# A change to a kernel

A Trainium2 kernel in raw Bass. Each change is traced through the code before it is run; then its result is given, and at the end why.

## The inputs

From the reference program:

~~~python
D_MODEL = 1024
BATCH = 1
SEQ = 512
DEPTH = 2
CHUNK = 64
Q_BLOCK = 128
DSA_Q_BLOCK = 64
ROPE_THETA = 10000.0
HEAD_DIM = 64
LN_EPS = 1e-5
DIFF_HEADS = 4
DIFF_V_DIM = 2 * HEAD_DIM
DSA_HEADS = 8
IDX_HEADS = 4
DSA_TOPK_MAX = 256
IDX_W_SCALE = (IDX_HEADS * HEAD_DIM) ** -0.5
FOX_HEADS = 8
N_BRANCH = 3
BRANCH_WIDTH = 512
N_EXPERTS = 32
N_GROUPS = 4
EXPERTS_PER_GROUP = N_EXPERTS // N_GROUPS
TOP_K = 2
D_EXPERT = 512
MOE_BLOCK = 128
DEEPNORM_ALPHA = (2 * DEPTH) ** 0.25
DEEPNORM_BETA = (8 * DEPTH) ** -0.25
DIFF_QK_WIDTH = DIFF_HEADS * 2 * HEAD_DIM
DIFF_V_WIDTH = DIFF_HEADS * DIFF_V_DIM
DSA_WIDTH = DSA_HEADS * HEAD_DIM
IDX_Q_WIDTH = IDX_HEADS * HEAD_DIM
FOX_WIDTH = FOX_HEADS * HEAD_DIM
IN_SPLITS = (DIFF_QK_WIDTH, DIFF_QK_WIDTH, DIFF_V_WIDTH,
             DSA_WIDTH, DSA_WIDTH, DSA_WIDTH,
             IDX_Q_WIDTH, HEAD_DIM, IDX_HEADS,
             FOX_WIDTH, FOX_WIDTH, FOX_WIDTH, FOX_HEADS,
             N_BRANCH * D_MODEL)
def setup_inputs(seed: int = 0) -> dict:
    key = jax.random.key(seed)
    ks = jax.random.split(key, 20)
    def nrm(k, shape, scale):
        return jax.random.normal(k, shape, jnp.float32) * scale
    x = nrm(ks[0], (BATCH, SEQ, D_MODEL), 1.0)
    offset = jax.random.randint(ks[1], (BATCH, 1), 0, SEQ, dtype=jnp.int32)
    positions = offset + jnp.arange(SEQ, dtype=jnp.int32)[None, :]
    return {
        'x': x,
        'positions': positions,
        'ln_in_g': 1.0 + nrm(ks[2], (D_MODEL,), 0.02),
        'ln_in_b': nrm(ks[3], (D_MODEL,), 0.02),
        'w_in': nrm(ks[4], (DEPTH, D_MODEL, IN_WIDTH), D_MODEL ** -0.5),
        'b_forget': 3.0 + nrm(ks[5], (DEPTH, FOX_HEADS), 0.5),
        'diff_lam': nrm(ks[6], (DEPTH, 4, HEAD_DIM), 0.1),
        'diff_norm_g': 1.0 + nrm(ks[7], (DEPTH, DIFF_V_DIM), 0.02),
        'w_br': nrm(ks[8], (DEPTH, N_BRANCH, BRANCH_WIDTH, D_MODEL),
                    BRANCH_WIDTH ** -0.5 * DEEPNORM_BETA),
        'w_o': nrm(ks[9], (DEPTH, D_MODEL, D_MODEL), D_MODEL ** -0.5 * DEEPNORM_BETA),
        'ln1_g': 1.0 + nrm(ks[10], (DEPTH, D_MODEL), 0.02),
        'ln1_b': nrm(ks[11], (DEPTH, D_MODEL), 0.02),
        'w_router': nrm(ks[12], (D_MODEL, N_EXPERTS), D_MODEL ** -0.5),
        'b_router': nrm(ks[13], (N_EXPERTS,), 0.01),
        'w_gate': nrm(ks[14], (DEPTH, N_EXPERTS, D_MODEL, D_EXPERT), D_MODEL ** -0.5),
        'w_up': nrm(ks[15], (DEPTH, N_EXPERTS, D_MODEL, D_EXPERT), D_MODEL ** -0.5),
        'w_down': nrm(ks[16], (DEPTH, N_EXPERTS, D_EXPERT, D_MODEL),
                      D_EXPERT ** -0.5 * DEEPNORM_BETA),
        'ln2_g': 1.0 + nrm(ks[17], (DEPTH, D_MODEL), 0.02),
        'ln2_b': nrm(ks[18], (DEPTH, D_MODEL), 0.02),
    }
def setup_inputs(seed=0):
    import zlib
    import numpy as np
    out = dict(_drawn_inputs(seed))
    spreads = {}
    factors = {'diff_norm_g': 3.552}
    for name, (base, spread) in spreads.items():
        noise = np.random.default_rng([zlib.crc32(name.encode()), seed]).standard_normal(out[name].shape)
        drawn = base * np.exp(spread * noise) if base else spread * noise
        out[name] = __import__('jax').numpy.asarray(drawn.astype(out[name].dtype))
    for name, factor in factors.items():
        out[name] = (out[name] * factor).astype(out[name].dtype)
    return out
~~~

## The kernel

This version passes the check below. Parts that the changes do not touch are left out, as marked.

~~~python
import math
from contextlib import ExitStack
import numpy as np
import concourse.bass as bass
from concourse import mybir
ALU = mybir.AluOpType
ACT = mybir.ActivationFunctionType
AX = mybir.AxisListType
F32 = mybir.dt.float32
BF16 = mybir.dt.bfloat16
I32 = mybir.dt.int32
F32R = mybir.dt.float32r
U32 = mybir.dt.uint32
P = 128
T = 512
NT = T // P
D = 1024
KD = D // P
DEPTH = 2
assert DEPTH == 2
HD = 64
# ... lines 22 to 24 left out
SCALE = HD ** -0.5
# ... lines 26 to 33 left out
BW = 512
KB = BW // P
IDX_H = 4
W_IN = 8012
COL = dict(dq=0, dk=512, dv=1024, sq=1536, sk=2048, sv=2560, iq=3072, ik=3328, iw=3392,
           fq=3396, fk=3908, fv=4420, ff=4932, g=4940)
# ... lines 40 to 49 left out
NTURN = NEXP // EPT
# ... lines 51 to 61 left out
    def __init__(self, book, name, sem, turns=NTURN):
        self.book, self.sem, self.turns = book, sem, turns
# ... lines 64 to 66 left out
        book.live[name] = self.n
    def tick(self, key=None, by=1):
        s = self.book.scope
        self.n[s] += by
        if key is not None:
            self.marks[key] = (s, self.n[s])
        return by
# ... lines 74 to 87 left out
    def at(self, key, l=0, i=NTURN - 1):
        s, n = self.marks.get(key, ("pre", 0))
        return self.value(s, n, l, i)
# ... lines 91 to 96 left out
        self.totals, self.marks, self.live, self.where, self.scope = {}, {}, {}, {}, "pre"
# ... lines 98 to 105 left out
        self.read = read
def trunk(nc, book, ins, out):
# ... lines 108 to 113 left out
    with ExitStack() as ctx:
        def sb(name, shape, dt=F32):
            return ctx.enter_context(nc.sbuf_tensor(name, shape, dt))
        def signal(name, turns=NTURN):
            return Signal(book, name, ctx.enter_context(nc.semaphore(name)), turns)
        ps = ctx.enter_context(nc.psum_tensor("ps", [P, 8, 512], F32))
        bank = [Bank(book, b, ps[:, b, :], ctx.enter_context(nc.semaphore(f"bank{b}_full")),
                     ctx.enter_context(nc.semaphore(f"bank{b}_read"))) for b in range(8)]
# ... lines 122 to 128 left out
        ring = sb("ring", [P, RING, PIECE])
# ... lines 130 to 144 left out
        br = sb("br", [P, NEXP])
        b_f = sb("b_f", [P, 1])
# ... lines 147 to 149 left out
        iw = sb("iw", [P, NT, IDX_H])
# ... lines 151 to 155 left out
        qT = scr[:, 0:2048].rearrange("p (b t) -> p b t", t=T)
# ... lines 157 to 169 left out
        wr = scr[:, 14336:14336 + KD * NEXP]
        relu = [scr[:, 14336:14848], scr[:, 14848:15360]]
        ffx, ffe = scr[0:8, 15360:15872], scr[0:8, 15872:16384]
        lamv = scr[:, 7680:7936].rearrange("p (a d) -> p a d", d=HD)
# ... lines 174 to 185 left out
        xT = [scr[:, 10240 + n * KD * C:10240 + (n + 1) * KD * C].rearrange("p (k c) -> p k c", c=C) for n in range(2)]
# ... lines 187 to 191 left out
        iwT = scr[0:IDX_H, 5120:5632]
# ... lines 193 to 237 left out
        small_land = signal("small_land")
# ... lines 239 to 241 left out
        hi_ready = signal("hi_ready")
        lo_ready = signal("lo_ready")
        unit_used = signal("unit_used")
        hT_hi_ready = signal("hT_hi_ready")
        wr_hi_ready = signal("wr_hi_ready")
        wr_ready = signal("wr_ready")
        dve_seq = signal("dve_seq")
        act_seq = signal("act_seq")
# ... lines 250 to 255 stand in the diff
        roped = signal("roped")
        turn_land = [signal(f"turn_land{n}") for n in range(2)]
        ffe_ready = signal("ffe_ready")
        ffl_ready = signal("ffl_ready")
        lam_prod = signal("lam_prod")
# ... lines 261 to 296 left out
        pieces = ["idx"]
        for b in BRANCHES:
            pieces += [b + "q", b + "k", b + "v", b + "g0", b + "g1", b + "br"]
        pieces += ["wo0", "wo1"]
        in_slot = {name: n % MRING for n, name in enumerate(pieces)}
        slots = [ring[:, s, :] for s in range(RING)]
# ... lines 303 to 316 stand in the diff
        def unit_part(part, name, q):
            k, c = raw_unit(name, q).shape[1:]
# ... lines 319 to 325 stand in the diff
                return ("g", name[0], 4 * int(name[2]) + q)
            return (name, q)
        def wait_unit_used(eng, name, q, l):
            key = unit_end(name, q)
            if key is None:
                eng.wait_ge(unit_used.sem, unit_used.at((name, q), l))
            else:
                b = book.where.get(key, 0)
                eng.wait_ge(bank[b].full.sem, bank[b].full.at(key, l))
        last_reader = {"wo0": ("m", NT - 1, 1), "wo1": ("m", NT - 1, 1)}
        for b in BRANCHES:
            last_reader[b + "br"] = ("br", b, KD - 1)
# ... lines 338 to 354 left out
        with nc.Block() as block:
            def over_load(sp, one, j, b):
# ... lines 357 to 359 left out
                for s, w in enumerate((w_gate, w_up, w_down)):
                    src = w[one, bass.ds(e, 1)].rearrange("o q p c -> p (o q c)")
# ... lines 362 to 382 left out
                book.scope = "tail"
                eng.reg_add(blocks_before[eng.engine], blocks_before[eng.engine], n_over)
            @block.sync
            def _(sp):
                book.scope = "pre"
# ... lines 388 to 395 stand in the diff
                    pos_land.sem, pos_land.tick("all", 16))
                sp.dma_start(cf[:, :], c_f32).then_inc(pos_land.sem, pos_land.tick("all", 16))
                sp.dma_start(h[:, :, :], x[0].rearrange("(t p) d -> p t d", p=P)).then_inc(
                    x_land.sem, x_land.tick("all", 16))
                for src, dst in ((c_bf16, cb[:, :]),
# ... lines 401 to 404 left out
                    sp.dma_start(dst, src).then_inc(const_land.sem, const_land.tick("all", 16))
                index_weights(slice(0, 1), "idx pre")
                count_blocks(sp)
                with sp.Fori(0, DEPTH) as l:
                    book.scope = "layer"
                    one = bass.ds(l, 1)
                    def multiplied(key, i=NTURN - 1):
                        b = book.where.get(key, 0)
                        sp.wait_ge(bank[b].full.sem, bank[b].full.at(key, l, i))
                        alone(sp)
                    def released(name):
                        if name in last_reader:
                            multiplied(last_reader[name])
                        else:
                            sp.wait_ge(lo_ready.sem, lo_ready.at((name, 3), l))
                            alone(sp)
                    for n, name in enumerate(pieces):
                        if name == "idx":
                            continue
                        s = in_slot[name]
                        if n == MRING:
                            sp.wait_ge(h_ready.sem, h_ready.start(l))
                            alone(sp)
                            for src, dst in (
                                    (b_forget[one, :].rearrange("o c -> c o"), b_f[FFT:FFT + 8, :]),
                                    (diff_lam[one].rearrange("o a d -> (o a d)").partition_broadcast(P),
                                     lamv[:, :, :].rearrange("p a d -> p (a d)")),
                                    (c_lam[one, :].rearrange("o c -> (o c)").partition_broadcast(P), laminit[:, :]),
                                    (diff_norm_g[one, :].rearrange("o c -> (o c)").partition_broadcast(P), norm_g[:, :])):
                                sp.dma_start(dst, src).then_inc(small_land.sem, small_land.tick("all", 16))
                        if n >= MRING:
                            released(pieces[n - MRING])
                        if name[1:] == "br":
                            parts = [(w_br[one, WBR[name[0]]].rearrange("o (k p) c -> p (o k) c", p=P), cols(s, KB))]
                        elif name[:2] == "wo":
                            r0 = int(name[2]) * BW
                            parts = [(w_o[one, r0:r0 + BW, :].rearrange("o (k p) c -> p (o k) c", p=P), cols(s, KB))]
                        else:
                            c = COL[name] if name in COL else COL["g"] + WBR[name[0]] * D + int(name[2]) * BW
                            parts = [(w_in[one, :, c:c + BW].rearrange("o (k p) c -> p (o k) c", p=P), cols(s))]
                        for src, dst in parts:
                            sp.dma_start(dst, src).then_inc(land[s].sem, land[s].tick(name, 16))
                    def expert_piece(n, key, e):
                        s, m = piece_slot(n), piece_of(n)[1]
                        src = (w_gate, w_up, w_down)[m][one, e].rearrange("o q p c -> p (o q c)")
# ... lines 450 to 453 left out
                    for n in range(XRING):
                        if n == 0:
                            multiplied(("o", "s", NSTEP - 1))
                        elif n == 1:
                            multiplied(("g", "s", KD - 1))
                        elif piece_slot(n) < MRING:
                            released([p_ for p_ in pieces if in_slot[p_] == piece_slot(n)][-1])
# ... lines 461 to 480 left out
                    overflow(sp, l, lambda j, b: over_load(sp, one, j, b))
# ... lines 482 to 489 left out
                    with sp.If(l < DEPTH - 1):
                        index_weights(slice(DEPTH - 1, DEPTH), "idx next")
# ... lines 492 to 501 left out
            def _(pe):
                mm = nc.tensor.matmul
                turn = {"pj": 0}
                def free(b, l=0, i=0):
                    pe.wait_ge(bank[b].read, bank[b].full.now(l, i))
                def filled(ins, b, key):
                    book.where[key] = b
                    ins.then_inc(bank[b].full.sem, bank[b].full.tick(key))
                def in_sbuf(b, key, l=0, i=NTURN - 1):
                    pe.wait_ge(bank[b].read, bank[b].full.at(key, l, i))
                def transpose_tile(key, t, l=0):
                    pe.wait_ge(h_ready.sem, h_ready.at((key, t), l))
                    for half in range(2):
                        b = 2 * (t % 2) + half
                        free(b, l)
                        for k in range(4):
                            kd = 4 * half + k
                            ins = nc.tensor.transpose(bank[b].t[:, k * P:(k + 1) * P],
                                                      h[:, t, kd * P:(kd + 1) * P], ident)
                        filled(ins, b, (key, t, half))
# ... lines 522 to 524 left out
                def split_product(out, a, b, first, last):
                    mm(out, a[0], b[1], start=first, stop=False)
                    mm(out, a[1], b[0], start=False, stop=False)
                    return mm(out, a[0], b[0], start=False, stop=last)
                def unit(name, q, l):
                    pe.wait_ge(lo_ready.sem, lo_ready.start(l) if unit_no[name, q] < 2 else lo_ready.at((name, q), l))
                    parts = [unit_part(part, name, q) for part in (w_hi, w_lo)]
                    return lambda k, c=slice(None): [part[:, k, c] for part in parts]
                def hT(k, c=slice(None)):
                    return hT_hi[:, k, c], hT_lo[:, k, c]
                def project(key, l, name, q, b=None):
                    if b is None:
                        b = turn["pj"] % 4
                        turn["pj"] += 1
                    w = unit(name, q, l)
                    free(b, l)
                    for k in range(KD):
                        ins = split_product(bank[b].t, w(k), hT(k), k == 0, k == KD - 1)
                    filled(ins, b, key)
                def projected(keys, l, name, first=0):
                    for n, key in enumerate(keys):
                        if n >= first:
                            project(key, l, name, n)
                def landed(name, l):
# ... lines 549 to 563 stand in the diff
                            pe.wait_ge(iwT_ready.sem, iwT_ready.at("iwT", l))
                            alone(pe)
                            free(6, l)
                            alone(pe)
                            for u in range(NT):
                                ins = nc.tensor.transpose(bank[6].t[:, u * IDX_H:(u + 1) * IDX_H], iwT[:, tok(u)],
                                                          ident[0:IDX_H, 0:IDX_H])
                            filled(ins, 6, "iw")
                        for hd in range(IDX_H):
                            free(hd, l)
                            rows = slice(HD * (hd % 2), HD * (hd % 2) + HD)
                            ins = mm(bank[hd].t[:, 0:width(t)], iqT[rows, hd // 2, tok(t)],
                                     ikT[rows, 0:width(t)], start=True, stop=True)
                            filled(ins, hd, ("logit", t, hd))
                    turn["pj"] = 0
# ... lines 579 to 585 stand in the diff
                    for q in range(4):
                        w = unit(name, q, l)
                        for t in range(NT):
                            b = (first + t) % 4
                            if q == 0:
                                free(b, l)
                            for k in range(2):
                                ins = split_product(bank[b].t, hT(2 * q + k, tok(t)), w(k), q + k == 0, q + k == 4)
# ... lines 594 to 597 left out
                def attention(br, l):
                    if br == "f":
                        pe.wait_ge(cum_ready.sem, cum_ready.at("cum", l))
                    else:
                        pe.wait_ge(roped.sem, roped.at((br + "k", KB - 1), l))
                    if br == "s":
                        pe.wait_ge(keep_ready.sem, keep_ready.at("keep", l))
                    for t in range(NT):
                        in_sbuf(book.where[(br + "v", t)], (br + "v", t), l)
                    def scores(n):
# ... lines 608 to 612 left out
                        for j in range(2):
                            rows = slice(HD * j, HD * j + HD)
                            mm(bank[2 * (n % 2) + j].t[:, 0:W], qT[rows, p, tok(t)], kT[rows, p, 0:W], start=True,
# ... lines 616 to 638 left out
                    def gate_half(n):
                        c, part = divmod(n, 2)
                        w = unit(br + "g" + str(c // 4), c % 4, l)
                        if part == 0:
                            free(6, l)
                        for k in range(part * KD // 2, (part + 1) * KD // 2):
                            ins = split_product(bank[6].t, w(k), hT(k), k == 0, k == KD - 1)
                        if part:
                            filled(ins, 6, ("g", br, c))
                    def values(n):
# ... lines 649 to 651 left out
                        if br == "d":
                            in_sbuf(pt_bank(br, 0), ("pt", br, n, 0), l)
# ... lines 654 to 656 left out
                        else:
                            for j in range(2):
                                in_sbuf(4 + j, ("pt", br, n, j), l)
                            for k in range(t + 1):
                                for j in range(2):
                                    ins = mm(bank[b].t[j * HD:(j + 1) * HD, 0:P],
                                             v[:, k, (2 * p + j) * HD:(2 * p + j + 1) * HD],
# ... lines 664 to 669 left out
                        filled(nc.tensor.transpose(bank[b].t[:, 0:P], onorm[n % 2], ident), b, ("on", n))
# ... lines 671 to 774 left out
                def expert_turn(l, i):
# ... lines 776 to 793 left out
                    def narrow(e):
# ... lines 795 to 797 left out
                        in_sbuf(3 + 2 * n, ("ht", e), l, i)
# ... lines 799 to 822 left out
                pe.wait_ge(const_land.sem, const_land.at("all"))
                transpose_h("ln0")
                pe.wait_ge(wr_ready.sem, wr_ready.at("wr"))
                for b in range(4, 8):
                    pe.sem_inc(bank[b].full.sem, bank[b].full.tick())
                    pe.sem_inc(bank[b].read, 1)
                pe.sem_inc(over_y.sem, over_y.tick())
                count_blocks(pe)
                with pe.Fori(0, DEPTH) as l:
                    book.scope = "layer"
                    for b in range(4):
                        pe.wait_ge(bank[b].read, bank[b].full.now(l))
# ... lines 835 to 848 left out
                    for b in range(8):
                        pe.wait_ge(bank[b].read, bank[b].full.now(l))
# ... lines 851 to 854 left out
            def _(act):
                rope_n = [0]
                split = [0]
                def filled(b, key, l=0, i=NTURN - 1):
                    act.wait_ge(bank[b].full.sem, bank[b].full.at(key, l, i))
                def in_sbuf(b, key, l=0, i=NTURN - 1):
                    act.wait_ge(bank[b].read, bank[b].full.at(key, l, i))
                def copy(dst, b, src, scale=1.0):
                    nc.scalar.activation(dst, src, ACT.Copy, scale=scale).then_inc(bank[b].read, 1)
                def take_hT(key, l=0, tiles=range(NT)):
                    for t in tiles:
                        for half in range(2):
                            b = 2 * (t % 2) + half
                            filled(b, (key, t, half), l)
                            nc.scalar.activation(hT_hi[:, 4 * half:4 * half + 4, tok(t)], bank[b].t.rearrange(
                                "p (k c) -> p k c", c=P), ACT.Copy).then_inc(hT_hi_ready.sem,
                                                                            hT_hi_ready.tick((key, t, half)))
                def split_to(last, l):
                    while split[0] <= unit_no[last]:
                        name, q = units[split[0]]
                        s = in_slot[name]
                        act.wait_ge(land[s].sem, land[s].start(l) if name == "idx" else land[s].at(name, l))
                        if split[0] >= 2:
                            wait_unit_used(act, *units[split[0] - 2], l)
                        nc.scalar.activation(unit_part(w_hi, name, q), raw_unit(name, q), ACT.Copy).then_inc(
                            hi_ready.sem, hi_ready.tick((name, q)))
                        split[0] += 1
                def split_first(when, l=0):
                    s = in_slot["idx"]
                    for q in range(2):
                        act.wait_ge(land[s].sem, land[s].at("idx " + when, l))
                        nc.scalar.activation(unit_part(w_hi, "idx", q), raw_unit("idx", q), ACT.Copy).then_inc(
                            hi_ready.sem, hi_ready.tick((when, q)))
                def take_z(key, l, scale=1.0, after=None):
                    r = rope_n[0]
                    rope_n[0] += 1
                    b = book.where.get(key, 0)
# ... lines 892 to 899 stand in the diff
                            turn_land[r % 2].sem, turn_land[r % 2].tick(r, 16))
                def plain(key, dst, l, sc):
                    b = book.where.get(key, 0)
                    filled(b, key, l)
                    copy(dst, b, bank[b].t, sc)
# ... lines 905 to 912 left out
                def take_projections(br, l):
                    if br != "f":
                        for c in (KD - 2, KD - 1):
                            before = BRANCHES[BRANCHES.index(br) - 1]
                            in_sbuf(c % 4, ("br", before, c), l)
                    for what in "qk":
                        for n in range(KB):
                            key = (br + what, n)
# ... lines 921 to 927 stand in the diff
                                if key == ("fq", 2):
                                    logarithm(l)
                            else:
                                take_z(key, l, sc)
                    split_to((br + "g0", 0), l)
                    for t in range(NT):
                        b = book.where.get((br + "v", t), 0)
                        filled(b, (br + "v", t), l)
                        copy(v[:, t, :], b, bank[b].t)
                    split_to((br + "g0", 1), l)
                def attention(br, l):
                    first = unit_no[br + "g0", 0]
                    for n in range(NSTEP + 4):
                        if n < NSTEP:
# ... lines 942 to 946 left out
                            for j in range(2):
                                b = 2 * (n % 2) + j
                                nc.scalar.activation(pbuf[:, n % 2, j, 0:W], bank[b].t[:, 0:W], ACT.Exp,
                                                     bias=neg_max[n % 2][:, j:j + 1],
                                                     accum_out=psum_row[n % 2][:, j:j + 1]).then_inc(bank[b].read, 1)
                        if 2 <= n < NSTEP + 2:
# ... lines 953 to 957 left out
                            copy(ptb[:, m % 2, 0:width(tile_of(m))], b, bank[b].t[:, 0:width(tile_of(m))])
                        if n < NSTEP and n % 2:
                            filled(6, ("g", br, n // 2), l)
                            copy(gate[:, n // 2, :], 6, bank[6].t)
                        if 3 <= n < NSTEP + 3:
# ... lines 963 to 968 left out
                            else:
                                copy(oT[:, m // NT, tok(tile_of(m))], b, bank[b].t[:, 0:P])
                        if br == "d" and n >= 4:
# ... lines 972 to 974 left out
                            copy(oT[:, m // NT, tok(tile_of(m))], b, bank[b].t[:, 0:P])
                        if n < NSTEP and n % 2:
                            split_to(units[first + min(n // 2 + 2, KD - 1)], l)
                def gates(br, l):
                    first = unit_no[br + "g0", 0]
                    in_sbuf(6, ("g", br, KD - 1), l)
                    alone(act)
                    for c in range(KD):
                        nc.scalar.activation(gate[:, c, :], gate[:, c, :], ACT.Sigmoid).then_inc(
                            gate_ready.sem, gate_ready.tick((br, c)))
                        if c in (1, 3):
                            split_to(units[min(first + KD + c // 2, len(units) - 1)], l)
# ... lines 987 to 990 left out
                act.wait_ge(const_land.sem, const_land.at("all"))
                nc.scalar.activation(wr_hi[:, 0:KD * NEXP], wr, ACT.Copy).then_inc(wr_hi_ready.sem, wr_hi_ready.tick("wr"))
                split_first("pre")
                take_hT("ln0")
                count_blocks(act)
                with act.Fori(0, DEPTH) as l:
                    book.scope = "layer"
                    rope_n[0] = 0
                    act.wait_ge(h_ready.sem, h_ready.start(l))
# ... lines 1000 to 1009 stand in the diff
                            filled(hd, ("logit", t, hd), l)
                            if m >= 2:
                                act.wait_ge(dve_seq.sem, dve_seq.at(("weighed", m - 2), l))
                            nc.scalar.activation(relu[m % 2][:, 0:width(t)], bank[hd].t[:, 0:width(t)],
                                                 ACT.Relu).then_inc(bank[hd].read, 1)
# ... lines 1015 to 1021 left out
                    nc.scalar.activation(affT, bank[4].t[0:NEXP, :], ACT.Sigmoid).then_inc(
                        bank[4].read, 1)
                    act.wait_ge(rows_written.sem, rows_written.at("all", l))
                    nc.scalar.activation(h[:, :, :], h[:, :, :], ACT.Copy, scale=ALPHA).then_inc(
                        h_scaled.sem, h_scaled.tick("h"))
                    with act.Fori(0, NTURN) as i:
# ... lines 1028 to 1034 left out
                        def y_out(e):
# ... lines 1036 to 1041 left out
                            copy(ysb[n], 6 + n, bank[6 + n].t)
# ... lines 1043 to 1053 left out
                    for t in range(NT // 2, NT):
                        act.wait_ge(got_land[t][0].sem, got_land[t][0].at("y", l))
                        nc.scalar.activation(got[t][0], got[t][0], ACT.Copy, scale=wts_keep[:, 0, t:t + 1]).then_inc(
# ... lines 1057 to 1062 left out
            def _(dve):
# ... lines 1064 to 1068 left out
                def filled(b, key, l=0, i=NTURN - 1):
                    dve.wait_ge(bank[b].full.sem, bank[b].full.at(key, l, i))
                def in_sbuf(b, key, l=0, i=NTURN - 1):
                    dve.wait_ge(bank[b].read, bank[b].full.at(key, l, i))
                def split_to(last, l):
                    while split[0] <= unit_no[last]:
                        name, q = units[split[0]]
                        dve.wait_ge(hi_ready.sem, hi_ready.at((name, q), l))
                        V.tensor_tensor(unit_part(w_lo, name, q), raw_unit(name, q),
                                        unit_part(w_hi, name, q).bitcast(F32), ALU.subtract).then_inc(
                            lo_ready.sem, lo_ready.tick((name, q)))
                        split[0] += 1
                def take_hT(key, t, l):
                    for half in range(2):
                        b = 2 * (t % 2) + half
                        dst = slice(4 * half, 4 * half + 4), tok(t)
                        dve.wait_ge(hT_hi_ready.sem, hT_hi_ready.at((key, t, half), l))
                        V.tensor_tensor(hT_lo[:, dst[0], dst[1]], bank[b].t.rearrange("p (k c) -> p k c", c=P),
                                        hT_hi[:, dst[0], dst[1]].bitcast(F32), ALU.subtract).then_inc(bank[b].read, 1)
                def split_first(when, l=0):
                    for q in range(2):
                        dve.wait_ge(hi_ready.sem, hi_ready.at((when, q), l))
                        V.tensor_tensor(unit_part(w_lo, "idx", q), raw_unit("idx", q),
                                        unit_part(w_hi, "idx", q).bitcast(F32), ALU.subtract).then_inc(
                            lo_ready.sem, lo_ready.tick((when, q)))
                def layer_norm(key, l, source):
                    def moments_of(t):
                        if key != "ln1":
                            source(t)
                        for half in range(2):
                            if key == "ln1":
                                source(t, half)
                            ins = V.bn_stats(stats[:, t, half, :], h[:, t, half * 512:(half + 1) * 512])
                            ins.then_inc(dve_seq.sem, dve_seq.tick())
                            if key == "ln1" and half == 0 and t:
# ... lines 1104 to 1109 left out
                        V.tensor_scalar(lameps[:, t:t + 1], moments[:, t, 1:2], EPS, None, ALU.add).then_inc(
                            moments_ready.sem, moments_ready.tick((key, t)))
                    def normalise(t):
# ... lines 1113 to 1117 left out
                        V.scalar_tensor_tensor(h[:, t, :], h[:, t, :], rstd[:, t:t + 1], ln_b,
                                               ALU.mult, ALU.add).then_inc(h_ready.sem, h_ready.tick((key, t)))
# ... lines 1120 to 1134 left out
                def rope(r, key, src_key, dst, l):
                    zb = book.where.get(src_key, 0)
                    in_sbuf(zb, src_key, l)
# ... lines 1138 to 1140 left out
                    V.tensor_tensor(dst, r1, r2, ALU.add).then_inc(roped.sem, roped.tick(("n", r)))
                    roped.marks[key] = roped.marks[("n", r)]
                    dve.wait_ge(roped.sem, roped.now(l))
                def index_scores(l):
                    m = 0
                    for t in range(1, NT):
                        W = width(t)
                        for hd in range(IDX_H):
                            in_sbuf(hd, ("logit", t, hd), l)
                            w1 = iw[:, t, hd:hd + 1]
                            if hd == 0:
                                ins = V.tensor_scalar(score[t], relu[m % 2][:, 0:W], w1, None, ALU.mult)
                            else:
                                ins = V.scalar_tensor_tensor(score[t], relu[m % 2][:, 0:W], w1, score[t], ALU.mult,
                                                             ALU.add)
                            link(ins, l, key=("weighed", m))
# ... lines 1157 to 1163 stand in the diff
                    dve.wait_ge(ffl_ready.sem, ffl_ready.at("ffl", l))
                    link(V.scalar_tensor_tensor(ffx, ffx, 0.0, ffe, ALU.min, ALU.subtract), l)
                    link(V.memset(c_parts, 0.0), l)
                    link(V.tensor_tensor_scan(cT, zeros[0:8, 0:1].to_broadcast([8, T]), ffx, 0.0, ALU.add, ALU.add), l)
                    rest = cT
# ... lines 1169 to 1192 left out
                def attention(br, l):
# ... lines 1194 to 1201 left out
                    def normalise(n):
# ... lines 1203 to 1206 left out
                        in_sbuf(b, ("score", br, n, 0), l)
                        in_sbuf(b + 1, ("score", br, n, 1), l)
                        link(V.reciprocal(r, psum_row[n % 2]), l)
                        if br == "d":
                            link(V.tensor_tensor(rcl[n % 2], r[:, 1:2], neg_lam, ALU.mult), l)
                            link(V.tensor_scalar(pb[1], pb[1], rcl[n % 2], None, ALU.mult), l)
                            V.scalar_tensor_tensor(pb[0], pb[0], r[:, 0:1], pb[1], ALU.mult, ALU.add).then_inc(
# ... lines 1214 to 1218 left out
                    def take_probs(n):
# ... lines 1220 to 1223 left out
                        V.tensor_copy(ptb[:, n % 2, 512:512 + W], bank[5].t[:, 0:W]).then_inc(bank[5].read, 1)
                    def head_norm(n):
# ... lines 1226 to 1228 left out
                        V.scalar_tensor_tensor(onorm[n % 2], bank[b].t[:, 0:P], rms[n % 2], norm_g[:, :], ALU.mult,
                                               ALU.mult).then_inc(bank[b].read, 1)
                    for n in range(NSTEP + 3):
# ... lines 1232 to 1239 left out
                        if 2 <= n < NSTEP and n % 2 == 0:
                            split_to(units[first + min(n // 2 + 1, KD - 1)], l)
                def gated_sum(br, l):
                    first = unit_no[br + "g0", 0]
                    for c in range(KD):
# ... lines 1245 to 1250 left out
                        V.tensor_tensor(dst, gate[:, c, :], bank[b].t, ALU.mult).then_inc(bank[b].read, 1)
                        in_sbuf(b, ("br", br, c), l)
                        if br != BRANCHES[0]:
                            V.tensor_tensor(yT[:, c, :], yT[:, c, :], prod, ALU.add).then_inc(
# ... lines 1255 to 1258 left out
                def mixer_rows(l):
                    def source(t, half):
# ... lines 1261 to 1263 left out
                        V.scalar_tensor_tensor(hh, hh, ALPHA, bank[b].t, ALU.mult, ALU.add).then_inc(
# ... lines 1265 to 1267 left out
                def route(l):
# ... lines 1269 to 1273 left out
                    V.tensor_copy(aff, bank[6].t[:, 0:P].rearrange("p (t e) -> p t e", e=NEXP)).then_inc(bank[6].read, 1)
# ... lines 1275 to 1307 left out
                    V.tensor_tensor(both, hot[:, 0], hot[:, 1], ALU.add).then_inc(hot_ready.sem, hot_ready.tick("hot"))
# ... lines 1309 to 1316 left out
                    V.tensor_scalar(ovc, bank[5].t[:, P:P + NEXP], -0.5 - 0.5 * C, 1.0 / C, ALU.add, ALU.mult).then_inc(
# ... lines 1318 to 1323 left out
                    L(V.tensor_scalar(quo, rank, 0.5 - 0.5 * C, 1.0 / C, ALU.add, ALU.mult))
                    L(V.tensor_scalar(quo, quo, MAGIC, None, ALU.add))
                    N(V.tensor_scalar(r8b, rank, float(C), None, ALU.is_ge))
                    N(V.tensor_scalar(quo, quo, MAGIC, None, ALU.subtract))
                    L(V.tensor_tensor_scan(cum, zeros[:, 0:NEXP], ovc, 0.0, ALU.add, ALU.add))
# ... lines 1329 to 1331 left out
                    L(V.tensor_reduce(bas, pick2, AX.X, ALU.add))
                    L(V.scalar_tensor_tensor(r8a, bas, float(NEXP - 1), quo, ALU.add, ALU.add))
                    L(V.tensor_tensor(r8a, r8a, eidf, ALU.subtract))
                    L(V.tensor_tensor(r8a, r8a, r8b, ALU.mult))
                    L(V.tensor_tensor(r8a, r8a, eidf, ALU.add))
                    L(V.scalar_tensor_tensor(slotf, quo, -float(C), rank, ALU.mult, ALU.add))
# ... lines 1338 to 1348 left out
                def schedule(l):
# ... lines 1350 to 1354 left out
                    L(V.tensor_reduce(schedf[:, 1:1 + NOV], ovt, AX.X, ALU.add))
# ... lines 1356 to 1358 left out
                def indices(l):
# ... lines 1360 to 1363 left out
                    V.scalar_tensor_tensor(x_at, at, 0.5, second, ALU.mult, ALU.add).then_inc(
                        dve_seq.sem, dve_seq.tick())
                    V.scalar_tensor_tensor(y_at, at, half_less, empty, ALU.add, ALU.add).then_inc(bank[5].read, 1)
                    dve.wait_ge(dve_seq.sem, dve_seq.now(l))
                    in_sbuf(5, "places", l)
                    V.scalar_tensor_tensor(x_at, x_at, -0.5, empty, ALU.add, ALU.add).then_inc(
# ... lines 1370 to 1373 left out
                def combine(l):
                    def source(t):
                        if t < NT // 2:
# ... lines 1377 to 1379 left out
                            link(V.scalar_tensor_tensor(h[:, t, :], got[t][0], wts_keep[:, 0, t:t + 1], h[:, t, :],
                                                        ALU.mult, ALU.add), l)
# ... lines 1382 to 1385 left out
                        V.scalar_tensor_tensor(h[:, t, :], got[t][1], wts_keep[:, 1, t:t + 1], h[:, t, :],
                                               ALU.mult, ALU.add).then_inc(got_used.sem, got_used.tick(t))
# ... lines 1388 to 1390 left out
                dve.wait_ge(pos_land.sem, pos_land.at("all"))
                link(V.tensor_copy(z[0], r1.bitcast(I32)))
                link(V.tensor_scalar(z[0], z[0], inv_freq, None, ALU.mult))
                link(V.tensor_scalar(r2, z[0], 1 / (2 * math.pi), MAGIC, ALU.mult, ALU.add))
                link(V.tensor_scalar(r2, r2, MAGIC, None, ALU.subtract))
                for c in (C1, C2, C3):
                    link(V.scalar_tensor_tensor(z[0], r2, -c, z[0], ALU.mult, ALU.add))
                link(V.tensor_scalar(z[1], z[0], math.pi / 2, None, ALU.add))
                link(V.tensor_scalar(r2, z[1], math.pi, -2 * math.pi, ALU.is_gt, ALU.mult))
                link(V.tensor_tensor(z[1], z[1], r2, ALU.add))
# ... lines 1401 to 1403 left out
                dve.wait_ge(x_land.sem, x_land.at("all"))
                dve.wait_ge(const_land.sem, const_land.at("all"))
# ... lines 1406 to 1408 left out
                V.tensor_tensor(wr_lo[:, 0:KD * NEXP], wr, wr_hi[:, 0:KD * NEXP].bitcast(F32), ALU.subtract).then_inc(
                    wr_ready.sem, wr_ready.tick("wr"))
                for part in (wr_hi, wr_lo):
                    V.memset(part[:, KD * NEXP:WRW].bitcast(F32), 0.0).then_inc(wr_ready.sem, wr_ready.tick("wr"))
                layer_norm("ln0", 0, lambda t: None)
                dve.wait_ge(pool_seq.sem, pool_seq.at("zeros"))
                count_blocks(dve)
                with dve.Fori(0, DEPTH) as l:
                    book.scope = "layer"
# ... lines 1418 to 1432 stand in the diff
                    in_sbuf(6, "iw", l)
                    index_scores(l)
                    for m in range(12):
                        split_to(units[unit_no["fq", 2] + m], l)
                        if m == 0:
                            dve.wait_ge(small_land.sem, small_land.at("all", l))
                            pairs = lamv[:, :, :].rearrange("p (a b) d -> p a b d", b=2)
                            link(V.tensor_tensor(pairs[:, :, 0, :], pairs[:, :, 0, :], pairs[:, :, 1, :], ALU.mult), l)
                            V.tensor_reduce(lamw[:, 2:4], pairs[:, :, 0, :], AX.X, ALU.add).then_inc(
# ... lines 1442 to 1448 left out
                    for br_ in BRANCHES:
                        if br_ != "f":
                            for what, dst in (("q", qT), ("k", kT)):
                                for n in range(KB):
                                    split_to(units[unit_no[br_ + what, n] + 2], l)
                                    rope(r, (br_ + what, n), (br_ + what, n), dst[:, n, :], l)
                                    r += 1
                            split_to((br_ + "g0", 1), l)
# ... lines 1457 to 1462 left out
                    def rows(e, i=0):
                        n = e % 2
                        filled(n, ("x", e), l, i)
                        V.tensor_copy(xT[n], bank[n].t.rearrange("p (k c) -> p k c", c=C)).then_inc(bank[n].read, 1)
                    rows(0)
                    rows(1)
                    with dve.Fori(0, NTURN) as i:
                        book.scope = "pair"
                        def hidden(e):
# ... lines 1472 to 1474 left out
                            V.tensor_tensor(hid[n], act_g[n], bank[b].t[C:2 * C, :], ALU.mult).then_inc(bank[b].read, 1)
                        def hidden_T(e):
# ... lines 1477 to 1479 left out
                            V.tensor_copy(hidT[n], bank[b].t[:, 0:FE * C].rearrange("p (k c) -> p k c", c=C)).then_inc(
                                bank[b].read, 1)
# ... lines 1482 to 1506 left out
            def _(pool):
# ... lines 1508 to 1520 left out
                def column(now, idx, blk, l=0, i=NTURN - 1):
                    G.tensor_copy(now, idx[:, blk]).then_inc(pool_seq.sem, pool_seq.tick())
                    pool.wait_ge(pool_seq.sem, pool_seq.now(l, i))
                    alone(pool)
                def over_column(now, idx, j, step, b):
                    G.tensor_copy(now, idx[:, bass.ds(j + NEXP, 1)]).then_inc(over_col.sem, over_col.tick())
# ... lines 1527 to 1544 left out
                pool.wait_ge(const_land.sem, const_land.at("all"))
# ... lines 1546 to 1548 left out
                with pool.Fori(0, DEPTH) as l:
                    book.scope = "layer"
                    for n in range(NSTEP):
                        pool.wait_ge(ssq_ready.sem, ssq_ready.at(n, l))
                        alone(pool)
                        G.tensor_scalar(rms_t[n % 2], ssq[n % 2], 1.0 / P, EPS, ALU.mult, ALU.add).then_inc(
# ... lines 1555 to 1564 left out
                    for t in range(NT):
# ... lines 1566 to 1568 left out
                        pool.dma_start(h_rows[tok(t), :], h[:, t, :]).then_inc(
                            rows_written.sem, rows_written.tick("all", 16))
                    norm_params("ln2", ln2_g, ln2_b, l)
                    pool.wait_ge(rows_written.sem, rows_written.at("all", l))
# ... lines 1573 to 1581 left out
                    with pool.Fori(0, NTURN) as i:
# ... lines 1583 to 1589 left out
                        def store(e):
                            n = e % 2
                            pool.wait_ge(bank[6 + n].read, bank[6 + n].full.at(("y", e), l, i))
# ... lines 1593 to 1625 left out
                    for t in range(NT):
                        if NT // 2 <= t + 1 < NT:
                            pool.wait_ge(got_weighed.sem, got_weighed.at(t + 1, l))
                            alone(pool)
                            G.tensor_tensor(h[:, t + 1, :], got[t + 1][0], h[:, t + 1, :], ALU.add).then_inc(
# ... lines 1631 to 1664 left out
    book = Book()
# ... lines 1666 to 1675 left out
~~~

## The check

Each version is built for the chip and then run in the instruction-level simulator with its race detector on. The run must end, and the outputs must be finite and agree with the reference within bounds. A version can fail by a data race, a semaphore race, a deadlock, NaN or inf, wrong values, a read of memory that it has not written, or a refusal by the build. The simulator fills memory that was never written with NaN and refuses most reads of bytes that still belong to an earlier tile.

## Change 1, to the kernel above

~~~diff
--- before.py
+++ after.py
@@ -250,6 +250,7 @@
         pool_seq = signal("pool_seq")
         moments_ready = signal("moments_ready")
         iwT_ready = signal("iwT_ready")
+        ik_copied = signal("ik_copied")
         rstd_ready = signal("rstd_ready")
         h_ready = signal("h_ready")
         angle_ready = signal("angle_ready")
@@ -303,14 +304,14 @@
         slots += [xslot[:, 0, :], xslot[:, 1, :], scr[:, 0:PIECE], wslot[:, :]]
         def cols(slot, k0=KD):
             return slots[slot].rearrange("p (k c) -> p k c", k=k0)
-        IDX_W, IWT, FFT = 424, 32, 64
+        IDX_W, IWT, FFT = 360, 64, 96
         idx_cols = ring[:, in_slot["idx"], 0:KD * IDX_W].rearrange("p (k c) -> p k c", c=IDX_W)
-        units = [(name, q) for name in pieces if name[1:] != "br" and name[:2] != "wo" for q in range(4)]
+        units = [(name, q) for name in pieces if name[1:] != "br" and name[:2] != "wo" for q in range(3 if name == "idx" else 4)]
         unit_no = {unit: n for n, unit in enumerate(units)}
         def raw_unit(name, q):
             w = cols(in_slot[name])
             if name == "idx":
-                return idx_cols[:, :, q * P:(q + 1) * P] if q < 3 else idx_cols[:, :, 352:IDX_W]
+                return idx_cols[:, :, q * P:min((q + 1) * P, IDX_W)]
             if name[1:] == "v":
                 return w[:, 2 * q:2 * q + 2, :]
             return w[:, :, q * P:(q + 1) * P]
@@ -319,7 +320,7 @@
             return part[:, unit_no[name, q] % 2, 0:k * c].rearrange("p (k c) -> p k c", c=c)
         def unit_end(name, q):
             if name == "idx":
-                return ("iq0", "iq1", "ik", "iwff")[q]
+                return ("iq0", "iq1", "ik")[q]
             if name[1:] == "v" and q < 3:
                 return None
             if name[1] == "g":
@@ -388,8 +389,8 @@
                 def index_weights(one, key):
                     s = in_slot["idx"]
                     for src, dst in ((w_in[one, :, COL["iq"]:COL["iw"]], idx_cols[:, :, 0:320]),
-                                     (w_in[one, :, COL["ik"]:COL["iw"] + 32], idx_cols[:, :, 320:416]),
-                                     (w_in[one, :, COL["ff"]:COL["ff"] + 8], idx_cols[:, :, 416:424])):
+                                     (w_in[one, :, COL["iw"]:COL["iw"] + 32], idx_cols[:, :, 320:352]),
+                                     (w_in[one, :, COL["ff"]:COL["ff"] + 8], idx_cols[:, :, 352:360])):
                         sp.dma_start(dst, src.rearrange("o (k p) c -> p (o k) c", p=P)).then_inc(
                             land[s].sem, land[s].tick(key, 16))
                 sp.dma_start(r1.bitcast(I32), positions[0].partition_broadcast(P)).then_inc(
@@ -549,15 +550,16 @@
                     s = in_slot[name]
                     pe.wait_ge(land[s].sem, land[s].at(name, l))
                 def index_logits(l):
-                    projected(["iq0", "iq1", "ik"], l, "idx")
-                    w = unit("idx", 3, l)
+                    projected(["iq0", "iq1"], l, "idx")
+                    w = unit("idx", 2, l)
                     b = turn["pj"] % 4
                     turn["pj"] += 1
                     free(b, l)
                     for k in range(KD):
-                        ins = split_product(bank[b].t[0:IDX_W - 352, :], w(k), hT(k), k == 0, k == KD - 1)
-                    filled(ins, b, "iwff")
-                    project(("fq", 0), l, "fq", 0, 4)
+                        ins = split_product(bank[b].t[0:IDX_W - 2 * P, :], w(k), hT(k), k == 0, k == KD - 1)
+                    filled(ins, b, "ik")
+                    for n in range(2):
+                        project(("fq", n), l, "fq", n, 4 + n)
                     pe.wait_ge(roped.sem, roped.at("ik", l))
                     for t in range(1, NT):
                         if t == 2:
@@ -579,7 +581,7 @@
                 def queries_keys_values(br, l):
                     for what in "qk":
                         name = br + what
-                        projected([(name, n) for n in range(KB)], l, name, int(name == "fq"))
+                        projected([(name, n) for n in range(KB)], l, name, 2 * int(name == "fq"))
                     name = br + "v"
                     first = turn["pj"]
                     turn["pj"] += NT
@@ -892,8 +894,14 @@
                     filled(b, key, l)
                     if r >= 2:
                         act.wait_ge(roped.sem, roped.at(("n", r - 2), l))
-                    copy(z[r % 2], b, bank[b].t, scale)
-                    in_sbuf(b, key, l)
+                    if key == "ik":
+                        for half in range(2):
+                            nc.scalar.activation(z[r % 2][half * HD:(half + 1) * HD, :], bank[b].t[0:HD, :],
+                                                 ACT.Copy).then_inc(ik_copied.sem, ik_copied.tick("ik"))
+                        act.wait_ge(ik_copied.sem, ik_copied.at("ik", l))
+                    else:
+                        copy(z[r % 2], b, bank[b].t, scale)
+                        in_sbuf(b, key, l)
                     alone(act)
                     for p0 in range(0, P, 32):
                         act.dma_start(z_turned[r % 2][p0:p0 + 32, :], z[r % 2][p0 ^ 32:(p0 ^ 32) + 32, :]).then_inc(
@@ -921,7 +929,7 @@
                             split_to(units[unit_no[key] + 2], l)
                             sc = SCALE if what == "q" else 1.0
                             if br == "f":
-                                if key != ("fq", 0):
+                                if key not in (("fq", 0), ("fq", 1)):
                                     plain(key, (qT if what == "q" else kT)[:, n, :], l, sc)
                                 if key == ("fq", 1):
                                     exponents(l)
@@ -1000,10 +1008,13 @@
                     act.wait_ge(dve_seq.sem, dve_seq.at("trig"))
                     split[0] = 2
                     for n, key in enumerate(("iq0", "iq1", "ik")):
-                        split_to(("idx", min(n + 2, 3)), l)
+                        if n < 2:
+                            split_to(units[n + 2], l)
                         take_z(key, l)
                     split_to(("fq", 1), l)
                     plain(("fq", 0), qT[:, 0, :], l, SCALE)
+                    split_to(("fq", 2), l)
+                    plain(("fq", 1), qT[:, 1, :], l, SCALE)
                     m = 0
                     for t in range(1, NT):
                         for hd in range(IDX_H):
@@ -1157,7 +1168,7 @@
                             m += 1
                         link(V.tensor_tensor(score[t][:, t * P:W], score[t][:, t * P:W], chunk_mask, ALU.add), l)
                 def forget_parts(l):
-                    in_sbuf(book.where.get("iwff", 0), "iwff", l)
+                    in_sbuf(book.where.get("ik", 0), "ik", l)
                     V.scalar_tensor_tensor(ffe, ffx, -1.0, ffx, ALU.mult, ALU.min).then_inc(
                         ffe_ready.sem, ffe_ready.tick("ffe"))
                 def forget_sums(l):
@@ -1418,15 +1429,15 @@
                     split[0] = 2
                     for r, (key, dst) in enumerate((("iq0", iqT[:, 0, :]), ("iq1", iqT[:, 1, :]), ("ik", ikT))):
                         split_to(units[r + 2], l)
+                        if key == "ik":
+                            b_iw = book.where.get("ik", 0)
+                            dve.wait_ge(ik_copied.sem, ik_copied.at("ik", l))
+                            V.tensor_scalar(iwT, bank[b_iw].t[IWT:IWT + IDX_H, :], (IDX_H * HD) ** -0.5, None,
+                                            ALU.mult).then_inc(iwT_ready.sem, iwT_ready.tick("iwT"))
+                            dve.wait_ge(small_land.sem, small_land.at("all", l))
+                            V.tensor_scalar(ffx, bank[b_iw].t[FFT:FFT + 8, :], b_f[FFT:FFT + 8, 0:1], None,
+                                            ALU.add).then_inc(bank[b_iw].read, 1)
                         rope(r, key, key, dst, l)
-                    split_to(("fq", 1), l)
-                    b_iw = book.where.get("iwff", 0)
-                    filled(b_iw, "iwff", l)
-                    V.tensor_scalar(iwT, bank[b_iw].t[IWT:IWT + IDX_H, :], (IDX_H * HD) ** -0.5, None,
-                                    ALU.mult).then_inc(iwT_ready.sem, iwT_ready.tick("iwT"))
-                    dve.wait_ge(small_land.sem, small_land.at("all", l))
-                    V.tensor_scalar(ffx, bank[b_iw].t[FFT:FFT + 8, :], b_f[FFT:FFT + 8, 0:1], None, ALU.add).then_inc(
-                        bank[b_iw].read, 1)
                     filled(6, "iw", l)
                     V.tensor_copy(iw[:, :, :], bank[6].t[:, 0:NT * IDX_H].rearrange("p (t c) -> p t c", c=IDX_H)).then_inc(
                         bank[6].read, 1)
~~~

### Trace

**Step 1. Hunks in order.**
- New semaphore `ik_copied`.
- `IDX_W, IWT, FFT` become 360, 64, 96. `units` drops `("idx", 3)`, and the last idx unit covers columns 256:360.
- `unit_end("idx", q)` now has three names.
- `index_weights` loads iq+ik to 0:320, iw+28 more columns to 320:352, ff to 352:360.
- `index_logits`: one 104-row product keyed "ik"; fq0 goes to bank 4 and fq1 to bank 5.
- `projected(..., 2 * ...)` skips fq0 and fq1.
- `take_z`: "ik" is copied twice into halves of `z`, ticking `ik_copied`.
- `take_projections` skips `plain` for fq0 and fq1.
- Scalar layer head: new split order and `plain(("fq", 1))`.
- `forget_parts` waits on "ik".
- Vector layer head: `iwT` and `ffx` are taken before the rope of "ik".

**Step 2. Columns and rows.** `min(384, 360)` gives 256:360, 104 columns. Output rows 0..63 are ik, 64..95 start with iw, 96..103 are ff. `IWT=64` and `FFT=96` match, both at quadrant starts. The `b_f` load uses `b_f[FFT:FFT + 8, :]`, rows 96..103, and the read uses the same rows. The three DMAs fill 320+32+8=360 columns, so nothing unwritten is multiplied.

**Step 3. Unit numbering.** Units are idx0=0, idx1=1, idx2=2, fq0=3, fq1=4, fq2=5. Total 3+60=63. Buffers alternate by `unit_no % 2`. Scalar splits unit 2 (n=0), unit 3 (n=1), then unit 4 after `take_z("ik")`, then unit 5. Unit 4 waits for "ik" full; unit 5 waits for fq0 full. Vector calls `split_to(units[r + 2])`: 2, 3, 4.

Is there a cycle? Vector at r=2 needs `hi_ready` of fq1, which Scalar gives after `take_z("ik")`. That call needs bank full for "ik" (lo of unit 2, already given at r=0) and `roped.at(("n", 0))`, given at r=0. The wait on `ik_copied` inside it is met by Scalar's own copies. Unit 5 needs fq0 full, which needs lo of unit 3 (r=1) and bank 4 free. The `plain` for fq1 needs lo of unit 4, given at the start of r=2. No cycle appears.

**Step 4. Bank holding "ik".** Scalar reads it twice, ticking `ik_copied` by 2. Vector waits `ik_copied.at("ik", l)` before `iwT`, so Scalar's reads are complete and the two engines do not meet in the bank. `ffx` gives the single `bank[b_iw].read` increment; Vector is strict FIFO, so `iwT` read first. One full tick, one read tick: counts agree. `rope` waits `in_sbuf(zb, "ik")`, met by `ffx`. The second copy reads PSUM rows 0..63 and writes SBUF rows 64..127, 4-byte data; `z` has all 128 rows before its turning DMAs, which follow the `ik_copied` wait and `alone(act)`.

**Step 5. `small_land` moved ahead of the rope.** SP issues those DMAs at `n == MRING` after only `h_ready.start(l)` and before any release, so the earlier wait cannot close a loop.

**Step 6. Bank 5 for fq1.** The pre-scope gives banks 4 to 7 a matching full and read increment, so `free(5, l)` passes at l=0. `plain` takes its bank from `book.where` and copies to `qT[:, 1, :]`. The score tiles' placement is left out, so no overlap can be claimed.

**Step 7. Who else names the removed unit `("idx", 3)`?** The unchanged SP helper reads:
`if name in last_reader: ... else: sp.wait_ge(lo_ready.sem, lo_ready.at((name, 3), l))`.
The loop calls `if n >= MRING: released(pieces[n - MRING])`. At n=MRING the argument is `pieces[0]`, which is "idx". The printed `last_reader` entries are wo0, wo1 and the `br` pieces, so "idx" takes the else branch with key `("idx", 3)`.

Does anything still tick that key? `lo_ready.tick((name, q))` runs over `units`, which end idx at q=2; `split_first` ticks `("pre", q)` style keys. So nothing does. `Signal.at` does `self.marks.get(key, ("pre", 0))`, which raises nothing and yields scope "pre", count 0. Lines of `value` are left out, but count 0 of "pre" cannot stand for unit 2's layer tick. The wait is effectively empty.

Can MRING exceed the 21 pieces and hide this? A piece of 8·512 fp32 is 16 KiB per partition; 21 such slots need 336 KiB against about 208 KiB usable. The branch runs.

**Step 8. What the lost wait guarded.** `in_slot` of `pieces[MRING]` is MRING % MRING = 0, the slot of "idx". SP at l=0 issues pieces 1 to MRING-1, waits `h_ready.start(0)` (the ln0 normalisation), issues the four small DMAs, then at once `sp.dma_start(dst, src)` into slot 0. Scalar meanwhile, after the same `h_ready` start and "trig", runs `split_to(units[2], l)`, reading `idx_cols[:, :, 256:360]`; Vector then subtracts from those same raw bytes. Nothing orders these two reads before the DMA's write. A row of 8·360=2880 fp32 lies inside the 4096-word slot row, so the bytes overlap. `alone(sp)` is left out, but it carries no key for these reads, and `h_ready.start` precedes both sides.

Do other waits cover it? The `small_land` DMAs are merely issued ahead; they wait for no idx reader. Idx units 0 and 1 were split before the layer, but unit 2 is split inside it. The gap repeats at l=1.

**Step 9. Secondary effects.** The same DMA raises `land[0]` while Scalar waits `land[s].start(l)` for idx; that threshold is already reachable from the earlier idx loads. If the DMA lands first, the ik, iw and ff weights are wrong too, but the unordered access is met before outputs are compared. The expert loads use `[...][-1]`, the last piece in a slot, which is not idx.

**Step 10. Weighing.** The layout, bank counts and new semaphore hold. The forecast rests on `released("idx")` looking up a mark that no longer exists: the load of `pieces[MRING]` into slot 0 would race with the Scalar and Vector reads of idx unit 2. A semaphore complaint on `land[0]` or wrong values are less likely first reports. A data race is expected.

Verdict before the run: it fails with a data race (chance of passing: 5 in 100).

### Result

The version failed with a data race.

~~~text
RaceCondition: Single-core race (core 0)
WRITE(ring) without proper synchronization with prior op READ(ring) which is DVE instruction #47, but this WRITE is only synchronized with DVE instructions through #44. The current op is SDMA packets on HWDGE queue of SP (qSPDynamicHW) engines 0,1,2,3,4,5,6,7,8,9,10,11,12,13,14,15 (#17 on engine 0).
Prior Instruction I-7485 : DVE TensorTensor wait:S[hi_ready]>=1 out=[dt.float32r@w_lo_set:[[2048, 128], [1, 1024]]] in=[dt.float32@ring_set:[[16384, 128], [360, 8], [1, 128]], dt.float32@w_hi_set:[[2048, 128], [1, 1024]]] op=AluOpType.subtract  update:S[lo_ready]++1
Current Instruction I-111 :  SP DMACopy out=[dt.float32@ring_set:[[16384, 128], [512, 8], [1, 512]], R64[SP_bcreg0_lo:SP_bcreg0_hi]] in=[dt.float32@in_w_in_set:R[SP_tmp_109][[8012, 128], [1025536, 8], [1, 512]], R64[SP_bcreg0_lo:SP_bcreg0_hi]] queue=qSPDynamicHW mode=Copy oob_is_err=True cce_op=AluOpType.bypass single_packet=False ant_dge_precooked=True  update:S[land0]+=16
~~~

## Trying a fix

Steps 7 and 8 found it: the missing `("idx", 3)` mark empties SP's wait before its 512-column write. DVE #47, waiting `hi_ready` >= 1, reads idx unit 0's 128 columns, not unit 2's; SP covers DVE only through #44. Waiting for unit 2's `lo_ready` orders all three units' reads.

~~~diff
--- before.py
+++ after.py
@@ -418,5 +418,5 @@
                             multiplied(last_reader[name])
                         else:
-                            sp.wait_ge(lo_ready.sem, lo_ready.at((name, 3), l))
+                            sp.wait_ge(lo_ready.sem, lo_ready.at((name, 2 if name == "idx" else 3), l))
                             alone(sp)
                     for n, name in enumerate(pieces):
~~~

Vector's subtraction of unit 2 follows its earlier idx reads and Scalar's `hi_ready` copies, so its tick covers both engines before slot 0 is overwritten. The small loads are issued before this wait, and unit 2 needs none of the later pieces, so no cycle appears. Remaining risks are left-out uses of the old unit, overlap of `qT[:, 1, :]` with scores, and the bank rotation after one projection fewer; the single restored wait outweighs them. Chance of passing: 82 in 100.

The patched version passed the check.

The patched version passed in the simulator and was not run on a chip. The patch cures the fault: it restores the wait on the last idx split and gives up no part of the change, and no overlap beyond the one that the race had taken. The pass does not single out the new bank for `("fq", 1)` or the earlier `ffx`. The forecast's risks over score placement and old uses of the unit were guesses at left-out lines.

## Why change 1 failed

Before the change `("idx", 3)` was ticked last of the idx splits, and that tick held SP's load of `pieces[MRING]` back from slot 0. Vector ticks `lo_ready` in order, and each low split waits for Scalar's high split, so a wait on the last idx unit covers every read of the raw idx weights.

The Trainium skill's architecture overview describes the engines as independent processors that synchronise only through semaphores. A chip could therefore overwrite the weights before they are read (not run).

The trace in hindsight. The forecast was right. Step 7 decided it: the helper still asks for `("idx", 3)`, and the `get` default hides the missing mark. Step 8's sentence "Idx units 0 and 1 were split before the layer, but unit 2 is split inside it" is true of the order on each engine, but it does not clear those two units, as the step takes it to. The reported read is 128 columns wide, whereas unit 2 has 104, so the read of an earlier unit was unprotected too: program order on Vector does not hold SP. The race agrees with step 7's reading of the unprinted `value`, and so does the pass of the patched version, which alters only that key. It also settles the order of reports in steps 9 and 10: the race comes before any complaint on `land[0]`.

To carry over. When a change shortens a list of pieces whose last index other code uses as a wait key, search every literal use of that index, above all where a missing mark silently defaults to a zero count.
